# Pooling branch and three-branch attention, gated, merged, projected and normalised

A Trainium2 kernel in Tile, and a series of changes to it. Each change is traced through the code, then its result is given.

The weights stream through 314 units: trip `s` of the main loop loads unit `s + 6`, cuts unit `s + 3` into a float32r high part and remainder, and runs the matmuls of unit `s`. Most matmuls are three products (`mm3`) that recover the precision, and results collect in PSUM tiles of the tags `P`, `S` and `T`. When the last unit of a chunk that has a `post` is done, that `post`, save for the last chunk's, queues a generator on lane `e` or `c`; trips 6 and 20 queue `norms` on `e` and `pool_bands` on `a`, and generators already queued queue the rest on `a`, `c` and `b`; the lanes stand in the order `e`, `a`, `c`, `b`, and `advance()` at the end of each trip steps the front generator of each lane once, in that order. These generators evacuate PSUM, transpose, build keys and values, and run the softmax of `attend`. The large SBUF tiles share 46 slots of tag `B` and 8 of tag `H`, and the framework derives the waits between engines from the order in which the code writes and reads each tile.

## The inputs

The reference program's inputs, by name, type and shape:

~~~text
x: float32 [1, 256, 2048]
norm_w: float32 [1, 2048]
w_in: float32 [1, 2048, 9264]
pool_mix: float32 [1, 4, 256, 256]
pool_scale: float32 [1, 1024]
cmp_pe_k: float32 [1, 32, 128]
cmp_w1_k: float32 [1, 32, 128, 256]
cmp_w2_k: float32 [1, 256, 128]
cmp_pe_v: float32 [1, 32, 128]
cmp_w1_v: float32 [1, 32, 128, 256]
cmp_w2_v: float32 [1, 256, 128]
w_pool_out: float32 [1, 1024, 2048]
w_nsa_out: float32 [1, 2048, 2048]
w_merge: float32 [1, 2048, 4096]
b_merge: float32 [1, 4096]
w_out: float32 [1, 2048, 2048]
final_norm_w: float32 [2048]
~~~

## The kernel

This version passes the check below.

~~~python
import math
from collections import deque
import numpy as np
import concourse.bass as bass
import concourse.bacc as bacc
import concourse.tile as tile
from concourse import mybir
from concourse.bass_utils import run_bass_kernel_spmd
F32 = mybir.dt.float32
F32R = mybir.dt.float32r
AF = mybir.ActivationFunctionType
OP = mybir.AluOpType
AX = mybir.AxisListType
PSUM = bass.MemoryType.PSUM
D = 2048
S = 256
KT = D // 128
PW = 1024
NQ, NKV, GRP, HD = 16, 4, 4, 128
KVW = NKV * HD
CB, CS, CH = 32, 16, 256
NCMP = (S - CB) // CS + 1
WINDOWS = (2, 4, 8, 16)
EPS = 1e-6
NEG = -1e30
SCALE = HD ** -0.5
NBR = 3 * NQ
U0 = 0
GP0 = U0 + PW
Q0 = GP0 + PW
KC0 = Q0 + D
VC0 = KC0 + KVW
KS0 = VC0 + KVW
VS0 = KS0 + KVW
KW0 = VS0 + KVW
VW0 = KW0 + KVW
GN0 = VW0 + KVW
GB0 = GN0 + D
PCOLS = list(range(U0, U0 + PW)) + list(range(GP0, GP0 + PW)) + list(range(GB0, GB0 + NBR))
PCH = [(0, 420), (420, 840), (840, 1260), (1260, 1680), (1680, 2096)]
CONST = {}
_off = 0
for _n, _w in (("ident", 128), ("m0", 272), ("m1", 272), ("cos", 128), ("sin", 256), ("inval", 1),
               ("pair", 2), ("ccos", 64), ("csin", 128), ("psc", 8), ("pek", 32), ("pev", 32),
               ("w2k", 256), ("w2v", 256)):
    CONST[_n] = (_off, _off + _w)
    _off += _w
NCONST = _off + (_off % 2)
NB = 1056
def tables():
    half = HD // 2
    inv = (10000.0 ** (-np.arange(half, dtype=np.float64) / half)).astype(np.float32)
    def rot(pos):
        ang = (pos.astype(np.float32)[:, None] * inv[None, :]).astype(np.float64)
        return np.cos(ang).astype(np.float32), np.sin(ang).astype(np.float32)
    t = {}
    t["ident"] = np.eye(128, dtype=np.float32)
    q = np.arange(128)
    causal = np.where(q[None, :] <= q[:, None], 0.0, NEG).astype(np.float32)
    n = np.arange(16)
    end = n * CS + CB - 1
    cm = [np.where((end[None, :] <= (i * 128 + q)[:, None]) & (n < NCMP)[None, :], 0.0, NEG).astype(np.float32)
          for i in range(2)]
    t["m0"] = np.concatenate([cm[0], causal, causal], 1)
    t["m1"] = np.concatenate([cm[1], np.zeros((128, 256), np.float32)], 1)
    c, s = rot(np.arange(S))
    t["cos"] = np.concatenate([c[:128], c[128:]], 1)
    t["sin"] = np.concatenate([-s[:128], s[:128], -s[128:], s[128:]], 1)
    t["inval"] = (q < CB - 1).astype(np.float32)[:, None]
    rows = np.arange(128)
    g = (rows % 32) // 16
    t["pair"] = np.stack([g == 0, g == 1], 1).astype(np.float32)
    c, s = rot(np.arange(NCMP) * CS + CB - 1)
    c, s = np.repeat(c, NKV, 0), np.repeat(s, NKV, 0)
    pad = np.zeros((128 - NCMP * NKV, half), np.float32)
    t["ccos"] = np.concatenate([c, pad], 0)
    t["csin"] = np.concatenate([np.concatenate([-s, s], 1), np.concatenate([pad, pad], 1)], 0)
    tt = np.arange(S)
    band = np.zeros((128, 4, 384), np.float32)
    icnt = np.zeros((4, S), np.float32)
    for gi, w in enumerate(WINDOWS):
        cnt = np.minimum(tt + 1, w).astype(np.float32)
        m = ((tt[:, None] <= tt[None, :]) & (tt[:, None] > tt[None, :] - w)).astype(np.float32)
        m -= np.diag(cnt)
        band[:, gi, :256] = m[:128]
        band[:, gi, 256:] = m[128:, 128:]
        icnt[gi] = 1.0 / cnt
    t["band"] = band.reshape(128, 1536)
    t["icnt"] = np.ascontiguousarray(np.broadcast_to(icnt.reshape(1, 1024), (128, 1024)))
    return t
class Unit:
    def __init__(self, n, mm=None, pre=None, post=None):
        self.n, self.mm, self.pre, self.post = n, mm, pre, post
        self.off = 0
def units_of(kind, i):
    if kind == "mix":
        return 2
    return 4 if kind == "po" else 8
def chunk(kind, i=0):
    return [(kind, i, j) for j in range(units_of(kind, i))]
def plan():
    seq = []
    for c in (("p", 0), ("p", 1), ("p", 2), ("mix", 0), ("p", 3), ("p", 4), ("kc", 0), ("vc", 0)):
        seq += chunk(*c)
    for w, pair in (("w1k", ("ks", "kw")), ("w1v", ("vs", "vw"))):
        big = chunk(pair[0]) + chunk(pair[1])
        for j, u in enumerate(chunk(w)):
            seq += big[2 * j:2 * j + 2] + [u]
    for i in range(4):
        for kind in ("gn", "q", "m", "po"):
            seq += chunk(kind, i)
    for c in (("m", 4), ("m", 5), ("no", 0), ("no", 1), ("m", 6), ("no", 2), ("m", 7), ("no", 3)):
        seq += chunk(*c)
    for i in range(4):
        seq += chunk("wo", i)
    return seq
KVCOL = {"kc": KC0, "vc": VC0, "ks": KS0, "kw": KW0, "vs": VS0, "vw": VW0}
def columns(kind, i):
    if kind == "p":
        return PCOLS[PCH[i][0]:PCH[i][1]]
    if kind in KVCOL:
        return slice(KVCOL[kind], KVCOL[kind] + KVW)
    if kind == "q":
        return slice(Q0 + i * 512, Q0 + i * 512 + 512)
    if kind == "gn":
        return slice(GN0 + i * 512, GN0 + i * 512 + 512)
    return slice(i * 512, i * 512 + 512)
def width(kind, i):
    return PCH[i][1] - PCH[i][0] if kind == "p" else 512
SOURCE = {"m": "w_merge", "po": "w_pool_out", "no": "w_nsa_out", "wo": "w_out"}
def pack_weights(a):
    packed = {}
    for kind, i, j in plan():
        if j:
            continue
        if kind == "mix":
            m = a["pool_mix"].reshape(4, 2, 128, 256).transpose(2, 0, 1, 3).reshape(128, 2, 1024)
            w = m.transpose(1, 0, 2)
        elif kind in ("w1k", "w1v"):
            w = a["cmp_w1_k" if kind == "w1k" else "cmp_w1_v"].reshape(2, 8, 2, 128, CH).transpose(1, 3, 2, 0, 4)
        else:
            w = a[SOURCE.get(kind, "w_in")]
            w = w.reshape(w.shape[-2], w.shape[-1])[:, columns(kind, i)]
            w = w.reshape(w.shape[0] // 256, 2, 128, -1).transpose(0, 2, 1, 3)
        packed[kind, i] = np.ascontiguousarray(w).reshape(w.shape[0], -1)
    return np.concatenate([packed[kind, i][j] for kind, i, j in plan()])
def body(nc, tc, d, out):
    wts, xT, xn, cst, bic, nwt, bmr, fnw = (d[k] for k in ("wts", "xT", "xn", "cst", "bic", "nwt", "bmr", "fnw"))
    sb = tc.alloc_tile_pool(name="sb", bufs=1)
    cp = tc.alloc_tile_pool(name="cp", bufs=1)
    pp = tc.alloc_tile_pool(name="pp", bufs=1, space=PSUM)
    def blk(dt, name, shape=None):
        t = sb.tile([128, NB], dt, tag="B", bufs=NBLK, name=name)
        return t
    def half(dt, name):
        return sb.tile([128, 512], dt, tag="H", bufs=NHALF, name=name)
    def small(cols, name, bufs=4):
        return sb.tile([128, cols], F32, tag=f"s{cols}", bufs=bufs, name=name)
    def psum(tag, name):
        return pp.tile([128, 512], F32, tag=tag, bufs={"P": 4, "S": 2, "T": 2}[tag], name=name)
    mm, act, dve, pool = nc.tensor.matmul, nc.scalar.activation, nc.vector, nc.gpsimd
    def split(hi, lo, src, scale=None, eng=None):
        if scale is None:
            act(hi, src, AF.Copy)
            (eng or dve).tensor_tensor(lo, src, hi.bitcast(F32), op=OP.subtract)
        else:
            act(hi, src, AF.Copy, scale=scale)
            dve.scalar_tensor_tensor(lo, src, scale, hi.bitcast(F32), op0=OP.mult, op1=OP.subtract)
    def split4(parts, srcs):
        for (hi, lo), x in zip(parts, srcs):
            act(hi, x, AF.Copy)
        for (hi, lo), x in zip(parts, srcs):
            dve.tensor_tensor(lo, x, hi.bitcast(F32), op=OP.subtract)
    def mm3(o, ah, al, bh, bl, start, stop):
        mm(o, ah, bh, start=start, stop=False)
        mm(o, ah, bl, start=False, stop=False)
        mm(o, al, bh, start=False, stop=stop)
    nw = cp.tile([128, KT], F32, name="nw")
    nc.scalar.dma_start(nw, nwt)
    ct = cp.tile([128, NCONST], F32, name="ct")
    def C(name, *s):
        a, b = CONST[name]
        return ct[:, a:b]
    rstd = cp.tile([128, 2], F32, name="rstd")
    cosr = cp.tile([128, 2, 64], F32, name="cosr")
    sinr = cp.tile([128, 2, 2, 64], F32, name="sinr")
    gates = cp.tile([128, NQ, 2, 3], F32, name="gates")
    ss = cp.tile([128, 2, 2], F32, name="ss")
    ss2 = cp.tile([128, 2, 5], F32, name="ss2")
    lanes = {k: deque() for k in "eacb"}
    def later(lane, gen):
        lanes[lane].append(gen)
    def advance():
        for qd in lanes.values():
            if qd:
                try:
                    next(qd[0])
                except StopIteration:
                    qd.popleft()
    def rsqrt(r, v):
        t = small(2, "rt")[:, :v.shape[1]]
        act(r, v, AF.Sqrt)
        dve.reciprocal(r, r)
        dve.tensor_tensor(t, r, r, op=OP.mult)
        dve.tensor_tensor(t, t, v, op=OP.mult)
        dve.tensor_scalar(t, t, -0.5, 1.5, op0=OP.mult, op1=OP.add)
        dve.tensor_tensor(r, r, t, op=OP.mult)
    xh, xl = [], []
    def x_piece(j):
        st = half(F32, f"xs{j}")
        for o in range(0, 512, 256 if j == 0 else 512):
            w = 256 if j == 0 else 512
            nc.sync.dma_start(st[:, o:o + w], xT[j][:, o:o + w])
            if j == 0:
                unit_load(0, o // 256)
        if j % 2 == 0:
            xh.append(blk(F32R, f"xh{j}"))
            xl.append(blk(F32R, f"xl{j}"))
        return st
    def x_split(j, st, k):
        kt = 2 * j + k
        o = (kt % 4) * 256
        split(xh[kt // 4][:, o:o + 256], xl[kt // 4][:, o:o + 256], st[:, k * 256:k * 256 + 256],
              scale=nw[:, kt:kt + 1])
    def xs(kt, tok):
        o = (kt % 4) * 256 + tok * 128
        return xh[kt // 4][:, o:o + 128], xl[kt // 4][:, o:o + 128]
    xnt = []
    def norm_load(k):
        b = blk(F32, f"xn{k}")
        nc.sync.dma_start(b[:, :1024], xn[k // 2 * 128:k // 2 * 128 + 128, k % 2 * 1024:k % 2 * 1024 + 1024])
        xnt.append(b)
    def norms():
        for k in range(4):
            b = xnt[k][:, :1024]
            act(b, b, AF.Square, accum_out=ss[:, k // 2, k % 2:k % 2 + 1])
            yield
        xnt.clear()
        v = small(2, "rv")
        dve.tensor_reduce(v, ss, axis=AX.X, op=OP.add)
        dve.tensor_scalar(v, v, 1.0 / D, EPS, op0=OP.mult, op1=OP.add)
        yield
        rsqrt(rstd, v)
        yield
        for tok in range(2):
            r = rstd[:, tok:tok + 1]
            dve.tensor_scalar(cosr[:, tok], C("cos")[:, tok * 64:tok * 64 + 64], r, None, op0=OP.mult)
            dve.tensor_scalar(sinr[:, tok].rearrange("p a b -> p (a b)"),
                              C("sin")[:, tok * 128:tok * 128 + 128], r, None, op0=OP.mult)
    uh = [None, None]
    ul = [None, None]
    gpn = [None, None]
    mixw = []
    gpT = []
    yph, ypl = [], []
    poolc = {}
    def evac_p(i, ps):
        c0, c1 = PCH[i]
        for tok in range(2):
            r = rstd[:, tok:tok + 1]
            a, b = c0, min(c1, PW)
            if a < b:
                if uh[tok] is None:
                    uh[tok], ul[tok] = blk(F32R, f"uh{tok}"), blk(F32R, f"ul{tok}")
                split(uh[tok][:, a:b], ul[tok][:, a:b], ps[tok][:, :b - a], scale=r)
            a, b = max(c0, PW), min(c1, 2 * PW)
            if a < b:
                if gpn[tok] is None:
                    gpn[tok] = blk(F32, f"gpn{tok}")
                act(gpn[tok][:, a - PW:b - PW], ps[tok][:, a - c0:b - c0], AF.Silu, scale=r)
            a, b = 2 * PW, c1
            if a < b:
                act(gates[:, :, tok, :], ps[tok][:, a - c0:b - c0].rearrange("p (h b) -> p h b", b=3),
                    AF.Sigmoid, scale=r)
            if tok == 0:
                yield
        if i == 2:
            later("a", pool_sums())
        if i == 4:
            later("a", pool_mix())
    plh, pll = [], []
    bt = []
    def pool_load():
        bt.extend(blk(F32, f"bt{k}") for k in range(3))
        for k, w in enumerate((1024, 512, 1024)):
            nc.sync.dma_start(bt[k][:, :w], bic[k][:, :w])
    def pool_bands():
        r1 = blk(F32R, "r1")
        r2 = blk(F32R, "r2")
        act(r1[:, :1024], bt[0][:, :1024], AF.Copy)
        act(r2[:, :512], bt[1][:, :512], AF.Copy)
        bt[:2] = [r1, r2]
        yield
    def pool_sums():
        r1, r2, ic = bt
        bt.clear()
        yield
        for j in range(8):
            g = j // 2
            ps = psum("T", f"pp{j}")[:, :256]
            c = slice(j * 128, j * 128 + 128)
            mm(ps, uh[0][:, c], r1[:, g * 256:g * 256 + 256], start=True, stop=False)
            mm(ps, ul[0][:, c], r1[:, g * 256:g * 256 + 256], start=False, stop=False)
            mm(ps[:, 128:], uh[1][:, c], r2[:, g * 128:g * 128 + 128], start=False, stop=False)
            mm(ps[:, 128:], ul[1][:, c], r2[:, g * 128:g * 128 + 128], start=False, stop=True)
            t = half(F32, f"pt{j}")[:, :256]
            dve.tensor_tensor(t, ps, ic[:, g * 256:g * 256 + 256], op=OP.mult)
            if j % 4 == 0:
                plh.append(blk(F32R, f"plh{j}"))
                pll.append(blk(F32R, f"pll{j}"))
            o = slice((j % 4) * 256, (j % 4) * 256 + 256)
            split(plh[-1][:, o], pll[-1][:, o], t, eng=pool)
            yield
    def pool_mix():
        yield
        for j in range(8):
            ps = psum("T", f"gt{j}")
            for tok in range(2):
                nc.tensor.transpose(ps[:, tok * 128:tok * 128 + 128], gpn[tok][:, j * 128:j * 128 + 128], C("ident"))
            if j % 4 == 0:
                gpT.append(blk(F32, f"gpT{j}"))
            act(gpT[-1][:, (j % 4) * 256:(j % 4) * 256 + 256], ps[:, :256], AF.Copy, scale=C("psc")[:, j:j + 1])
            if j % 2:
                yield
        for j in range(8):
            g, dt = divmod(j, 2)
            ps = psum("T", f"mz{j}")[:, :256]
            for c2 in range(2):
                k = g * 2 + c2
                wh, wl = mixw[k // 4]
                o = (k % 4) * 256 + dt * 128
                ah, al = wh[:, o:o + 128], wl[:, o:o + 128]
                o = (k % 4) * 256
                mm3(ps, ah, al, plh[k // 4][:, o:o + 256], pll[k // 4][:, o:o + 256], c2 == 0, c2 == 1)
            t = half(F32, f"yt{j}")[:, :256]
            o = slice((j % 4) * 256, (j % 4) * 256 + 256)
            dve.tensor_tensor(t, ps, gpT[j // 4][:, o], op=OP.mult)
            if j % 4 == 0:
                yph.append(blk(F32R, f"yph{j}"))
                ypl.append(blk(F32R, f"ypl{j}"))
            split(yph[-1][:, o], ypl[-1][:, o], t, eng=pool)
            yield
    KTt = [blk(F32R, f"KT{h}") for h in range(NKV)]
    Vt = {}
    cst_ = {}
    vstk = cp.tile([96, NKV, 128], F32R, name="vstk")
    def kth(h, a, b):
        return KTt[h][:, a:b], KTt[h][:, 528 + a:528 + b]
    def rope(ps, tok, name):
        a, b = half(F32, name + "a"), half(F32, name + "b")
        v = ps.rearrange("p (h e c) -> p h e c", h=4, e=2)
        bv = b.rearrange("p (h e c) -> p h e c", h=4, e=2)
        cb = cosr[:, tok][:, None, :].to_broadcast([128, 8, 64])
        dve.tensor_tensor(a.rearrange("p (h c) -> p h c", c=64), ps.rearrange("p (h c) -> p h c", c=64), cb, op=OP.mult)
        for e in range(2):
            sbv = sinr[:, tok, e][:, None, :].to_broadcast([128, 4, 64])
            dve.tensor_tensor(bv[:, :, e], v[:, :, 1 - e], sbv, op=OP.mult)
        pool.tensor_tensor(a, a, b, op=OP.add)
        return a
    def evac_ck(kind, ps):
        nat = []
        for tok in range(2):
            t = half(F32, f"{kind}n{tok}")
            act(t, ps[tok], AF.Copy, scale=rstd[:, tok:tok + 1])
            nat.append(t)
            if tok == 0:
                yield
        later("c", comp_in(kind, nat))
    def comp_in(kind, nat):
        A = [blk(F32, f"{kind}A{i}") for i in range(2)]
        st = [blk(F32R, f"{kind}S{i}") for i in range(4)]
        cst_[kind] = st
        pe = C("pek" if kind == "kc" else "pev")
        for tok in range(2):
            ps = psum("T", f"{kind}t{tok}")
            for h in range(4):
                nc.tensor.transpose(ps[:, h * 128:h * 128 + 128], nat[tok][:, h * 128:h * 128 + 128], C("ident"))
            yield
            pv = ps.rearrange("p (h j r) -> p h j r", h=4, r=16)
            for w in range(2):
                j0, j1 = (0, 8 - tok) if w == 0 else (1 - tok, 8)
                n0 = tok * 8 + j0 - w
                o = A[w][:, :960].rearrange("p (r n h) -> p h n r", r=16, h=4)
                for h in range(4):
                    dve.tensor_tensor(o[:, h, n0:n0 + j1 - j0, :], pv[:, h, j0:j1, :],
                                      pe[:, w * 16:w * 16 + 16][:, None, :].to_broadcast([128, j1 - j0, 16]), op=OP.add)
            yield
        for w in range(2):
            for hf in range(2):
                s = st[w * 2 + hf][:, :960].rearrange("p (r m) -> p r m", m=120)
                a = A[w][:, hf * 480:hf * 480 + 480].rearrange("p (r m) -> p r m", m=60)
                split(s[:, :, :60], s[:, :, 60:], a, eng=pool)
            yield
    def mm_w1(kind, j, ps, hl):
        wh, wl = hl
        st = cst_["kc" if kind == "w1k" else "vc"]
        for k in range(2):
            r = 2 * j + k
            for w in range(2):
                s = st[w * 2 + r // 8][:, (r % 8) * 120:(r % 8) * 120 + 120]
                o = k * 512 + w * 256
                mm(ps[:120, :256], s, wh[:, o:o + 256], start=(r == 0 and w == 0), stop=False)
                mm(ps[:120, :256], s, wl[:, o:o + 256], start=False, stop=(r == 15 and w == 1))
    def comp_out(kind, ps):
        sfx = kind[-1]
        t = half(F32, f"c{sfx}o")
        act(t[:120, :256], ps[:120, :256], AF.Copy)
        yield
        yield
        pt = psum("T", f"c{sfx}t")
        for f in range(2):
            nc.tensor.transpose(pt[:, f * 120:f * 120 + 120], t[:120, f * 128:f * 128 + 128], C("ident")[:120, :120])
        pv = pt[:, :240].rearrange("p (f a m) -> p f a m", f=2, a=2)
        t1 = half(F32, f"c{sfx}1")
        h1 = t1[:, :120].rearrange("p (f m) -> p f m", f=2)
        act(h1, pv[:, :, 0], AF.Copy)
        dve.tensor_tensor(h1, pv[:, :, 1], h1, op=OP.add)
        yield
        w2 = C("w2" + sfx)
        if sfx == "k":
            act(h1, h1, AF.Silu)
            yield
            yield
            po = psum("T", "cko")
            for f in range(2):
                mm(po[:60, :128], h1[:, f], w2[:, f * 128:f * 128 + 128], start=f == 0, stop=f == 1)
            kr = half(F32, "ckr")
            x = po[:60, :128]
            cb = C("ccos")[:60, None, :].to_broadcast([60, 2, 64])
            dve.tensor_tensor(kr[:60, :128].rearrange("p (e c) -> p e c", e=2), x.rearrange("p (e c) -> p e c", e=2), cb,
                              op=OP.mult)
            for e in range(2):
                dve.tensor_tensor(kr[:60, 128 + e * 64:192 + e * 64], x[:, 64 - e * 64:128 - e * 64],
                                  C("csin")[:60, e * 64:e * 64 + 64], op=OP.mult)
            dve.tensor_tensor(kr[:60, :128], kr[:60, :128], kr[:60, 128:256], op=OP.add)
            yield
            yield
            pt = psum("T", "ckT")
            nc.tensor.transpose(pt[:, :60], kr[:60, :128], C("ident")[:60, :60])
            pv = pt[:, :60].rearrange("p (n h) -> p h n", h=4)
            split4([kth(h, 0, 15) for h in range(4)], [pv[:, h] for h in range(4)])
            for h in range(4):
                hi, lo = kth(h, 15, 16)
                dve.memset(hi.bitcast(F32), 0.0)
                dve.memset(lo.bitcast(F32), 0.0)
            yield
        else:
            hv = half(F32, "cvh")
            hs = blk(F32, "cvs")
            hvv = hv[:, :120].rearrange("p (f n h) -> p f n h", f=2, h=4)
            act(hv[:, :120].rearrange("p (f m) -> p f m", f=2), h1, AF.Silu)
            hsv = hs[:, :768].rearrange("p (f h c n) -> p f h c n", f=2, h=4, n=16)
            dve.memset(hs[:, :768], 0.0)
            for f in range(2):
                for h in range(4):
                    dve.tensor_copy(hsv[:, f, h, :, :15], hvv[:, f, :, h][:, None, :].to_broadcast([128, 6, 15]))
            yield
            yield
            po = psum("T", "cvo")
            for h in range(4):
                for f in range(2):
                    mm(po[:96, h * 128:h * 128 + 128], hs[:, f * 384 + h * 96:f * 384 + h * 96 + 96],
                       w2[:, f * 128:f * 128 + 128], start=f == 0, stop=f == 1)
            vf = vstk.rearrange("p h e -> p (h e)")
            act(vf, po[:96], AF.Copy)
            dve.tensor_tensor(vf[32:64], po[32:64], vf[32:64].bitcast(F32), op=OP.subtract)
            yield
    def evac_k(kind, ps):
        b = 0 if kind == "ks" else 1
        rot = []
        for tok in range(2):
            rot.append(rope(ps[tok], tok, f"{kind}r{tok}"))
            if tok == 0:
                yield
        later("a", keys(kind, b, rot))
    def keys(kind, b, rot):
        yield
        for tok in range(2):
            pt = psum("T", f"{kind}T{tok}")
            for h in range(4):
                nc.tensor.transpose(pt[:, h * 128:h * 128 + 128], rot[tok][:, h * 128:h * 128 + 128], C("ident"))
            a = 16 + tok * 256 + b * 128
            split4([kth(h, a, a + 128) for h in range(4)], [pt[:, h * 128:h * 128 + 128] for h in range(4)])
            if tok == 0:
                yield
    def evac_v(kind, ps):
        b = 0 if kind == "vs" else 1
        for tok in range(2):
            t = Vt[tok, b] = blk(F32R, f"V{tok}{b}")
            split(t[:, :512], t[:, 512:1024], ps[tok], scale=rstd[:, tok:tok + 1])
            if tok == 0:
                yield
    qTt, gnT = {}, {}
    def evac_q(i, ps):
        rot = []
        for tok in range(2):
            rot.append(rope(ps[tok], tok, f"q{i}r{tok}"))
            if tok == 0:
                yield
        later("a", queries(i, rot))
    def queries(i, rot):
        yield
        qTt[i] = (blk(F32R, f"qh{i}"), blk(F32R, f"ql{i}"))
        for tok in range(2):
            pt = psum("T", f"qT{i}{tok}")
            for h in range(4):
                nc.tensor.transpose(pt[:, h * 128:h * 128 + 128], rot[tok][:, h * 128:h * 128 + 128], C("ident"))
            hi, lo = (x[:, :1024].rearrange("p (h t) -> p h t", h=4)[:, :, tok * 128:tok * 128 + 128] for x in qTt[i])
            split(hi, lo, pt.rearrange("p (h t) -> p h t", h=4))
            if tok == 0:
                yield
        for pr in range(2):
            later("b", attend(i, pr))
    def evac_gn(i, ps):
        nat = []
        for tok in range(2):
            t = half(F32, f"gn{i}{tok}")
            act(t, ps[tok], AF.Silu, scale=rstd[:, tok:tok + 1])
            nat.append(t)
            if tok == 0:
                yield
        later("a", gate_t(i, nat))
    def gate_t(i, nat):
        yield
        gnT[i] = blk(F32, f"gnT{i}")
        for tok in range(2):
            pt = psum("T", f"gT{i}{tok}")
            for h in range(4):
                nc.tensor.transpose(pt[:, h * 128:h * 128 + 128], nat[tok][:, h * 128:h * 128 + 128], C("ident"))
            act(gnT[i][:, :1024].rearrange("p (h t) -> p h t", h=4)[:, :, tok * 128:tok * 128 + 128],
                pt.rearrange("p (h t) -> p h t", h=4), AF.Copy)
            yield
    yTt = {}
    def attend(hk, pr):
        nm = f"{hk}{pr}"
        Cn = small(192, f"Cn{nm}", bufs=2)
        Cv = Cn.rearrange("p (i c g n) -> p i c g n", i=2, c=3, g=2)
        P1h, P1l, P0 = blk(F32R, f"P1h{nm}"), blk(F32R, f"P1l{nm}"), blk(F32R, f"P0{nm}")
        v1h, v1l = (x[:, :1024].rearrange("p (k g q) -> p k g q", k=4, g=2) for x in (P1h, P1l))
        v0h, v0l = (P0[:, a:a + 512].rearrange("p (k g q) -> p k g q", k=2, g=2) for a in (0, 512))
        qh, ql = qTt[hk]
        Ss, cfs = {}, {}
        SC = ((0, 0, 272, 0, C("m0")), (1, 0, 272, 272, C("m1")), (1, 272, 528, 544, C("m0")[:, 16:]))
        def scores(g, js):
            hd = pr * 2 + g
            if g not in Ss:
                Ss[g] = blk(F32, f"S{nm}{g}")
            Sg = Ss[g]
            for j in js:
                tok, a, b, o, m = SC[j]
                ps = psum("S", f"S{nm}{g}{j}")[:, :b - a]
                qo = hd * 256 + tok * 128
                kh, kl = kth(hk, a, b)
                mm3(ps, qh[:, qo:qo + 128], ql[:, qo:qo + 128], kh, kl, True, True)
                dve.tensor_tensor(Sg[:, o:o + b - a], ps, m, op=OP.add)
        def probs(g):
            Sg = Ss[g]
            mx = small(6, f"mx{nm}{g}")
            sm = small(6, f"sm{nm}{g}")
            dve.tensor_reduce(mx[:, 1:3], Sg[:, 16:272].rearrange("p (b k) -> p b k", b=2), axis=AX.X, op=OP.max)
            t1 = Sg[:, 288:800].rearrange("p (k b c) -> p b k c", k=2, b=2)
            dve.tensor_reduce(mx[:, 4:6], t1, axis=AX.XY, op=OP.max)
            cc = Sg[:, :544].rearrange("p (i c) -> p i c", i=2)[:, :, :16]
            dve.tensor_reduce(mx.rearrange("p (i b) -> p i b", i=2)[:, :, 0], cc, axis=AX.X, op=OP.max)
            dve.tensor_scalar(mx, mx, -1e29, -SCALE, op0=OP.max, op1=OP.mult)
            cfs[g] = mx, sm
        def expo(g):
            Sg = Ss[g]
            mx, sm = cfs[g]
            for i in range(2):
                for b in range(3):
                    k = i * 3 + b
                    s = part(Sg, i, b)
                    act(s, s, AF.Exp, bias=mx[:, k:k + 1], scale=SCALE, accum_out=sm[:, k:k + 1])
        def part(Sg, i, b):
            if b == 0:
                return Sg[:, i * 272:i * 272 + 16]
            if i == 0:
                return Sg[:, b * 128 - 112:b * 128 + 16]
            return Sg[:, 288:800].rearrange("p (k b c) -> p b k c", k=2, b=2)[:, b - 1]
        def weigh(g):
            Sg, sm = Ss[g], cfs[g][1]
            dve.tensor_tensor(sm[:, 0:1], sm[:, 0:1], C("inval"), op=OP.add)
            dve.reciprocal(sm, sm)
            dve.tensor_tensor(sm, sm, gates[:, hk * 4 + pr * 2 + g].rearrange("p i b -> p (i b)"), op=OP.mult)
            for i in range(2):
                dve.tensor_scalar(Cv[:, i, :, g], part(Sg, i, 0)[:, None, :].to_broadcast([128, 3, 16]),
                                  sm[:, i * 3:i * 3 + 1], None, op0=OP.mult)
                for b in range(1, 3):
                    s = part(Sg, i, b)
                    dve.tensor_scalar(s, s, sm[:, i * 3 + b:i * 3 + b + 1], None, op0=OP.mult)
        def turn1(g):
            Sg = Ss[g]
            p1 = psum("T", f"p1{nm}{g}")
            for k in range(4):
                nc.tensor.transpose(p1[:, k * 128:k * 128 + 128], Sg[:, 288 + k * 128:416 + k * 128], C("ident"))
            split(v1h[:, :, g], v1l[:, :, g], p1.rearrange("p (k q) -> p k q", k=4))
        def turn0(g):
            Sg = Ss[g]
            p0 = psum("T", f"p0{nm}{g}")
            for k in range(2):
                nc.tensor.transpose(p0[:, k * 128:k * 128 + 128], Sg[:, 16 + k * 128:144 + k * 128], C("ident"))
            split(v0h[:, :, g], v0l[:, :, g], p0[:, :256].rearrange("p (k q) -> p k q", k=2))
        yield
        scores(0, (0, 1))
        yield
        scores(0, (2,))
        probs(0)
        yield
        expo(0)
        yield
        weigh(0)
        scores(1, (0, 1))
        yield
        scores(1, (2,))
        probs(1)
        turn1(0)
        yield
        expo(1)
        turn0(0)
        yield
        weigh(1)
        yield
        turn1(1)
        yield
        turn0(1)
        pc = psum("T", f"pc{nm}")
        for i in range(2):
            nc.tensor.transpose(pc[:96, i * 128:i * 128 + 128], Cn[:, i * 96:i * 96 + 96], C("ident"))
        Pc = half(F32R, f"Pc{nm}")
        Pv = Pc[:96].rearrange("p (i g q) -> p i g q", i=2, g=2)
        pcv = pc[:96, :256].rearrange("p (i q) -> p i q", i=2)
        for g in range(2):
            act(Pv[:, :, g], pcv, AF.Copy, scale=C("pair")[:96, g:g + 1])
            dve.scalar_tensor_tensor(Pv[64:96, :, g], pcv[64:96], C("pair")[64:96, g:g + 1],
                                     Pv[64:96, :, g].bitcast(F32), op0=OP.mult, op1=OP.subtract)
        yield
        po = psum("S", f"po{nm}")
        pov = po.rearrange("p (g t) -> p g t", g=2)
        hs = slice(hk * 128, hk * 128 + 128)
        hs2 = slice(512 + hk * 128, 640 + hk * 128)
        for i in range(2):
            o = pov[:, :, i * 128:i * 128 + 128]
            mm(o, vstk[:, hk], Pv[:, i], start=True, stop=False)
            n = 2 * (i + 1)
            vh, vl = (v0h, v0l) if i == 0 else (v1h, v1l)
            for k in range(n):
                V = Vt[k // 2, k % 2]
                mm3(o, V[:, hs], V[:, hs2], vh[:, k], vl[:, k], False, k == n - 1)
        yield
        if pr == 0:
            yTt[hk] = (blk(F32R, f"yh{hk}"), blk(F32R, f"yl{hk}"))
        t = half(F32, f"y{nm}")
        cs = slice(pr * 512, pr * 512 + 512)
        dve.tensor_tensor(t, po, gnT[hk][:, cs], op=OP.mult)
        split(yTt[hk][0][:, cs], yTt[hk][1][:, cs], t, eng=pool)
    gm = {}
    merged = {}
    mh, ml = [], []
    bbt = {}
    def load_bias(i):
        bbt[i] = half(F32, f"bb{i}")
        nc.sync.dma_start(bbt[i], bmr[:, i * 512:i * 512 + 512].to_broadcast([128, 512]))
    def evac_m(i, ps):
        bb = bbt.pop(i)
        gm[i] = blk(F32, f"gm{i}")
        for tok in range(2):
            t = gm[i][:, tok * 512:tok * 512 + 512]
            dve.scalar_tensor_tensor(t, ps[tok], rstd[:, tok:tok + 1], bb, op0=OP.mult, op1=OP.add)
            act(t, t, AF.Sigmoid)
            if tok == 0:
                yield
    def evac_po(i, ps):
        g = gm.pop(i)
        for tok in range(2):
            if i % 2 == 0:
                merged[tok, i // 2] = blk(F32, f"mg{tok}{i}")
            dve.tensor_tensor(merged[tok, i // 2][:, (i % 2) * 512:(i % 2) * 512 + 512], ps[tok],
                              g[:, tok * 512:tok * 512 + 512], op=OP.mult)
            if tok == 0:
                yield
    def evac_no(i, ps):
        g = gm.pop(4 + i)
        for tok in range(2):
            t = g[:, tok * 512:tok * 512 + 512]
            m = merged[tok, i // 2][:, (i % 2) * 512:(i % 2) * 512 + 512]
            dve.tensor_tensor(t, ps[tok], t, op=OP.mult)
            pool.tensor_tensor(m, m, t, op=OP.add)
            if tok == 0:
                yield
        later("a", merge_t(i))
    def merge_t(i):
        yield
        mh.append(blk(F32R, f"mh{i}"))
        ml.append(blk(F32R, f"ml{i}"))
        for tok in range(2):
            m = merged[tok, i // 2]
            pt = psum("T", f"mT{i}{tok}")
            for h in range(4):
                o = (i % 2) * 512 + h * 128
                nc.tensor.transpose(pt[:, h * 128:h * 128 + 128], m[:, o:o + 128], C("ident"))
            hi, lo = (x[i][:, :1024].rearrange("p (h t) -> p h t", h=4)[:, :, tok * 128:tok * 128 + 128] for x in (mh, ml))
            split(hi, lo, pt.rearrange("p (h t) -> p h t", h=4))
            if tok == 0:
                yield
    fn = []
    ot = {}
    xrt = {}
    vs_ = {}
    def load_res(i):
        if not fn:
            act(small(1, "warm"), rstd[:, :1], AF.Sqrt)
            for k in range(2):
                f = blk(F32, f"fn{k}")
                nc.sync.dma_start(f[:, :1024], fnw[:, k * 1024:k * 1024 + 1024].to_broadcast([128, 1024]))
                fn.append(f)
        xrt[i] = blk(F32, f"xr{i}")
        nc.sync.dma_start(xrt[i][:, :1024].rearrange("p (t c) -> p t c", t=2),
                          xn.rearrange("(t p) c -> p t c", p=128)[:, :, i * 512:i * 512 + 512])
    def residual(i, tok, ps, a, b, eng):
        if (tok, i // 2) not in ot:
            ot[tok, i // 2] = blk(F32, f"ot{tok}{i}")
        c = slice((i % 2) * 512 + a, (i % 2) * 512 + b)
        o = ot[tok, i // 2][:, c]
        xr = xrt[i][:, tok * 512 + a:tok * 512 + b]
        k = 4 if a else i
        dve.tensor_tensor(xr, ps, xr, op=OP.add)
        act(o, xr, AF.Square, accum_out=ss2[:, tok, k:k + 1])
        eng.tensor_tensor(o, xr, fn[i // 2][:, c], op=OP.mult)
    def evac_wo(i, ps):
        for tok in range(2):
            residual(i, tok, ps[tok], 0, 512, pool)
            if tok == 0:
                yield
    def begin(tok, n):
        v = vs_[tok] = small(1, f"fv{tok}")
        dve.tensor_reduce(v, ss2[:, tok, :n], axis=AX.X, op=OP.add)
        dve.tensor_scalar(v, v, 1.0 / D, EPS, op0=OP.mult, op1=OP.add)
    def finish(tok, n):
        v, r = vs_[tok], small(1, f"fr{tok}")
        dve.tensor_scalar(v, ss2[:, tok, n:n + 1], 1.0 / D, v, op0=OP.mult, op1=OP.add)
        rsqrt(r, v)
        rows = slice(tok * 128, tok * 128 + 128)
        o = ot[tok, 0][:, :1024]
        dve.tensor_scalar(o, o, r, None, op0=OP.mult)
        nc.sync.dma_start(out[rows, :1024], o)
        o = ot[tok, 1][:, :1024]
        act(o[:, :512], o[:, :512], AF.Copy, scale=r)
        dve.tensor_scalar(o[:, 512:], o[:, 512:], r, None, op0=OP.mult)
        nc.sync.dma_start(out[rows, 1024:], o)
    def act_of(kind, kt, tok):
        if kind == "po":
            h, l, k = yph[kt // 4], ypl[kt // 4], kt % 4
        elif kind == "no":
            (h, l), k = yTt[kt // 4], kt % 4
        elif kind == "wo":
            h, l, k = mh[kt // 4], ml[kt // 4], kt % 4
        else:
            return xs(kt, tok)
        o = k * 256 + tok * 128
        return h[:, o:o + 128], l[:, o:o + 128]
    def chunk_units(kind, i):
        w = width(kind, i)
        nk = 8 if kind == "po" else 16
        last = kind == "wo" and i == 3
        ps = {}
        held = []
        def mm_tok(j, hl, k, tok, a=0, b=w):
            wh, wl = hl
            if (tok, a) not in ps:
                ps[tok, a] = psum("P", f"{kind}{i}{tok}{a}")
            kt = 2 * j + k
            ah, al = act_of(kind, kt, tok)
            mm3(ps[tok, a][:, :b - a], ah, al, wh[:, k * w + a:k * w + b], wl[:, k * w + a:k * w + b],
                kt == 0, kt == nk - 1)
        def mk(j):
            def f(hl):
                for k in range(2):
                    for tok in range(1 if last else 2):
                        mm_tok(j, hl, k, tok)
                if last:
                    held.append((j, hl))
            return f
        evac = {"p": evac_p, "q": evac_q, "gn": evac_gn, "m": evac_m, "po": evac_po, "no": evac_no, "wo": evac_wo}
        def post():
            if last:
                begin(0, 3)
                residual(3, 0, ps[0, 0], 0, 512, dve)
                finish(0, 3)
                for a in (0, 256):
                    for j, hl in held:
                        for k in range(2):
                            mm_tok(j, hl, k, 1, a, a + 256)
                    residual(3, 1, ps[1, a][:, :256], a, a + 256, dve)
                    if a == 0:
                        begin(1, 4)
                finish(1, 4)
                return
            p = [ps[t, 0][:, :w] for t in range(2)]
            if kind in evac:
                later("e", evac[kind](i, p))
            else:
                later("e", (evac_ck if kind in ("kc", "vc") else evac_k if kind in ("ks", "kw") else evac_v)(kind, p))
        pre = {"m": load_bias, "wo": load_res}.get(kind)
        n = units_of(kind, i)
        return [Unit(2 * w, mk(j), pre if j == 2 else None, post if j == n - 1 else None) for j in range(n)]
    def w1_units(kind):
        box = []
        def mk(j):
            def f(hl):
                if not box:
                    box.append(psum("S", kind))
                mm_w1(kind, j, box[0], hl)
            return f
        def post():
            later("c", comp_out(kind, box[0]))
        return [Unit(1024, mk(j), None, post if j == 7 else None) for j in range(8)]
    made = {}
    units = []
    for kind, i, j in plan():
        if (kind, i) not in made:
            if kind == "mix":
                made[kind, i] = [Unit(1024, mixw.append) for _ in range(2)]
            elif kind in ("w1k", "w1v"):
                made[kind, i] = w1_units(kind)
            else:
                made[kind, i] = chunk_units(kind, i)
        units.append(made[kind, i][j])
        units[-1].i = i
    off = 0
    for u in units:
        u.off = off
        off += 128 * u.n
    N = len(units)
    raw, hl, xst = {}, {}, {}
    def unit_load(s, k=None):
        u = units[s]
        if s not in raw:
            raw[s] = blk(F32, f"w{s}")
        c = slice(0, u.n) if k is None else slice(k * u.n // 2, (k + 1) * u.n // 2)
        nc.sync.dma_start(raw[s][:, c], wts[u.off:u.off + 128 * u.n].rearrange("(p n) -> p n", p=128)[:, c])
    def load(s):
        if s >= N:
            return
        if s < 8:
            xst[s] = x_piece(s)
        if s:
            unit_load(s)
        if s == 2:
            nc.scalar.dma_start(ct, cst)
        if 9 <= s < 13:
            norm_load(s - 9)
        if s == 18:
            pool_load()
        if units[s].pre:
            units[s].pre(units[s].i)
    def cut(s):
        if s >= N:
            return
        u = units[s]
        h, l = blk(F32R, f"h{s}"), blk(F32R, f"l{s}")
        r = raw.pop(s)
        n = u.n // 2
        if s < 8:
            st = xst.pop(s)
            for k in range(2):
                x_split(s, st, k)
                if s == 0:
                    split(h[:, k * n:k * n + n], l[:, k * n:k * n + n], r[:, k * n:k * n + n])
        if s:
            split(h[:, :u.n], l[:, :u.n], r[:, :u.n])
        hl[s] = (h, l)
    for s in range(AHEAD):
        load(s)
    for s in range(CUT):
        cut(s)
    for s in range(N):
        load(s + AHEAD)
        cut(s + CUT)
        u = units[s]
        u.mm(hl.pop(s))
        if s == 6:
            later("e", norms())
        if s == 20:
            later("a", pool_bands())
        if u.post:
            u.post()
        advance()
    assert not any(lanes.values()), "work left over"
    for p in (pp, cp, sb):
        p.release()
NBLK = 46
NHALF = 8
AHEAD = 6
CUT = 3
def build():
    nc = bacc.Bacc("TRN2", target_bir_lowering=False, num_devices=1, dynamic_dma_scratch_size=1024)
    return nc
def kernel(**inputs):
    a = {k: np.asarray(v) for k, v in inputs.items()}
    t = tables()
    x = a["x"].reshape(S, D)
    arrays = {}
    arrays["wts"] = pack_weights(a)
    arrays["xT"] = np.ascontiguousarray(x.T.reshape(8, 2, 128, S).transpose(0, 2, 1, 3)).reshape(8, 128, 512)
    arrays["xn"] = np.ascontiguousarray(x)
    t["psc"] = np.ascontiguousarray(a["pool_scale"].reshape(8, 128).T)
    t["pek"] = np.ascontiguousarray(a["cmp_pe_k"].reshape(CB, HD).T)
    t["pev"] = np.ascontiguousarray(a["cmp_pe_v"].reshape(CB, HD).T)
    t["w2k"] = np.ascontiguousarray(a["cmp_w2_k"].reshape(2, 128, HD).transpose(1, 0, 2)).reshape(128, 256)
    t["w2v"] = np.ascontiguousarray(a["cmp_w2_v"].reshape(2, 128, HD).transpose(1, 0, 2)).reshape(128, 256)
    cst = np.zeros((128, NCONST), np.float32)
    for k, (lo, hi) in CONST.items():
        cst[:, lo:hi] = t[k]
    arrays["cst"] = cst
    band = t["band"].reshape(128, 4, 384)
    bic = np.zeros((3, 128, 1024), np.float32)
    bic[0] = band[:, :, :256].reshape(128, 1024)
    bic[1, :, :512] = band[:, :, 256:].reshape(128, 512)
    bic[2] = t["icnt"]
    arrays["bic"] = bic
    arrays["nwt"] = np.ascontiguousarray(a["norm_w"].reshape(KT, 128).T)
    arrays["bmr"] = np.ascontiguousarray(a["b_merge"].reshape(1, 2 * D))
    arrays["fnw"] = np.ascontiguousarray(a["final_norm_w"].reshape(1, D))
    nc = build()
    d = {k: nc.dram_tensor(k, v.shape, F32, kind="ExternalInput").ap() for k, v in arrays.items()}
    out = nc.dram_tensor("out", (S, D), F32, kind="ExternalOutput").ap()
    with tile.TileContext(nc) as tc:
        with tc.manual_schedule():
            body(nc, tc, d, out)
    r = run_bass_kernel_spmd(nc, [arrays], core_ids=[0])
    return r.results[0]["out"].reshape(1, S, D)
~~~

## The check

Each version is built for the chip and then run in the instruction-level simulator with its race detector on. The run must end, and the outputs must be finite and agree with the reference within bounds. A version can fail by a data race (a PSUM bank conflict among them), a semaphore race, a deadlock, NaN or inf, wrong values, a read of memory that it has not written, or a refusal by the build. The simulator fills memory that was never written with NaN and refuses most reads of bytes that still belong to an earlier tile. Tile gives a tile its slot at its first write; tiles of one tag take their slots in the order in which the code first writes them, while other ready work may be reordered; a deadlock over slots is found when the kernel is built.

## Change 1, to the kernel above

~~~diff
--- before.py
+++ after.py
@@ -312,7 +312,6 @@
             split(plh[-1][:, o], pll[-1][:, o], t, eng=pool)
             yield
     def pool_mix():
-        yield
         for j in range(8):
             ps = psum("T", f"gt{j}")
             for tok in range(2):
@@ -405,7 +404,6 @@
         sfx = kind[-1]
         t = half(F32, f"c{sfx}o")
         act(t[:120, :256], ps[:120, :256], AF.Copy)
-        yield
         yield
         pt = psum("T", f"c{sfx}t")
         for f in range(2):
~~~

The change removes the opening `yield` of `pool_mix` and one of the two `yield`s after the first copy in `comp_out`, so both generators trace their later work one step sooner. Two things are to be checked: whether `gpn`, `mixw`, `plh` and `pll` are written before `pool_mix` reads them, and whether the `T` and `H` slots still free up in the new order of first writes.

`plan()` puts `mix` at units 24 and 25 and the last `p` chunk at units 34 to 41. `evac_p(4)` steps at trips 41 and 42, writes the last `gpn` columns of both tokens, and only then calls `later("a", pool_mix())`; lane `a` starts it in the same `advance()`. `mixw.append` ran at trips 24 and 25, and `pool_sums` filled `plh` and `pll` over trips 25 to 32. Every operand is written in code order before `pool_mix` reads it, so each reader is ordered behind its writer.

`pool_mix` now transposes at trips 42 to 45 and mixes at 46 to 53, and each `gt` and `mz` tile is read out within its step. `comp_in` alone holds a `T` tile over a `yield`, for `kc` at 50 to 51 and 52 to 53 and, after `pool_mix`, for `vc` at 58 to 61, so at most two `T` tiles are open for two slots. `comp_out` opens and closes its transpose tile within trip 82, after `keys` has closed its own. Around these steps at most three of eight `H` tiles are open, so every first write finds a slot whose readers precede it.

Verdict: it passes the check.

Result: the version passed the check.

## Change 2, to the kernel above

~~~diff
--- before.py
+++ after.py
@@ -420,7 +420,6 @@
         if sfx == "k":
             act(h1, h1, AF.Silu)
             yield
-            yield
             po = psum("T", "cko")
             for f in range(2):
                 mm(po[:60, :128], h1[:, f], w2[:, f * 128:f * 128 + 128], start=f == 0, stop=f == 1)
@@ -433,7 +432,6 @@
                 dve.tensor_tensor(kr[:60, 128 + e * 64:192 + e * 64], x[:, 64 - e * 64:128 - e * 64],
                                   C("csin")[:60, e * 64:e * 64 + 64], op=OP.mult)
             dve.tensor_tensor(kr[:60, :128], kr[:60, :128], kr[:60, 128:256], op=OP.add)
-            yield
             yield
             pt = psum("T", "ckT")
             nc.tensor.transpose(pt[:, :60], kr[:60, :128], C("ident")[:60, :60])
~~~

The change drops one `yield` before the `cko` matmuls and one before the `ckT` transpose in the key branch of `comp_out`. Two things are to be checked: whether `h1` and `kr` are complete before the tensor engine reads them without the extra step, and whether the `T` and `H` tiles of `comp_out` still get slots without a circular wait against the other lanes.

The last `w1k` unit is unit 81, so `comp_out` copies `t` at trip 81, builds `h1` at 83 and traces `act(h1, h1, AF.Silu)` at 84. The `cko` matmuls now stand at trip 85, one step after that write. The three products into `kr` and the closing add are traced at 85, and the `ckT` transpose at 86. A `yield` carries no synchronisation: the tensor engine's reads follow the writes in the code, and the framework orders each such pair, with a semaphore wait where one is needed. Both tiles are complete when they are read.

For the slots, `cko` is read by the `kr` products in its own step, and `ckT` by `split4` in its own step. `keys` for `kw` uses `T` at trips 82 and 83; lane `a` is then empty until trip 114, and lane `b` until 124. One `T` tile is therefore open at a time for two slots. `t` closes at 83, before `h1` opens, so at most two of this generator's `H` tiles are open, and no lane waits on it for a slot.

Verdict: it passes the check.

Result: the version passed the check.

## Change 3, on top of change 1

~~~diff
--- before.py
+++ after.py
@@ -166,11 +166,6 @@
         else:
             act(hi, src, AF.Copy, scale=scale)
             dve.scalar_tensor_tensor(lo, src, scale, hi.bitcast(F32), op0=OP.mult, op1=OP.subtract)
-    def split4(parts, srcs):
-        for (hi, lo), x in zip(parts, srcs):
-            act(hi, x, AF.Copy)
-        for (hi, lo), x in zip(parts, srcs):
-            dve.tensor_tensor(lo, x, hi.bitcast(F32), op=OP.subtract)
     def mm3(o, ah, al, bh, bl, start, stop):
         mm(o, ah, bh, start=start, stop=False)
         mm(o, ah, bl, start=False, stop=False)
@@ -234,14 +229,13 @@
         for k in range(4):
             b = xnt[k][:, :1024]
             act(b, b, AF.Square, accum_out=ss[:, k // 2, k % 2:k % 2 + 1])
-            yield
+            if k < 3:
+                yield
         xnt.clear()
         v = small(2, "rv")
         dve.tensor_reduce(v, ss, axis=AX.X, op=OP.add)
         dve.tensor_scalar(v, v, 1.0 / D, EPS, op0=OP.mult, op1=OP.add)
-        yield
         rsqrt(rstd, v)
-        yield
         for tok in range(2):
             r = rstd[:, tok:tok + 1]
             dve.tensor_scalar(cosr[:, tok], C("cos")[:, tok * 64:tok * 64 + 64], r, None, op0=OP.mult)
@@ -284,16 +278,13 @@
         bt.extend(blk(F32, f"bt{k}") for k in range(3))
         for k, w in enumerate((1024, 512, 1024)):
             nc.sync.dma_start(bt[k][:, :w], bic[k][:, :w])
-    def pool_bands():
+    def pool_sums():
+        b1, b2, ic = bt
+        bt.clear()
         r1 = blk(F32R, "r1")
         r2 = blk(F32R, "r2")
-        act(r1[:, :1024], bt[0][:, :1024], AF.Copy)
-        act(r2[:, :512], bt[1][:, :512], AF.Copy)
-        bt[:2] = [r1, r2]
-        yield
-    def pool_sums():
-        r1, r2, ic = bt
-        bt.clear()
+        act(r1[:, :1024], b1[:, :1024], AF.Copy)
+        act(r2[:, :512], b2[:, :512], AF.Copy)
         yield
         for j in range(8):
             g = j // 2
@@ -418,7 +409,6 @@
         if sfx == "k":
             act(h1, h1, AF.Silu)
             yield
-            yield
             po = psum("T", "cko")
             for f in range(2):
                 mm(po[:60, :128], h1[:, f], w2[:, f * 128:f * 128 + 128], start=f == 0, stop=f == 1)
@@ -432,12 +422,12 @@
                                   C("csin")[:60, e * 64:e * 64 + 64], op=OP.mult)
             dve.tensor_tensor(kr[:60, :128], kr[:60, :128], kr[:60, 128:256], op=OP.add)
             yield
-            yield
             pt = psum("T", "ckT")
             nc.tensor.transpose(pt[:, :60], kr[:60, :128], C("ident")[:60, :60])
             pv = pt[:, :60].rearrange("p (n h) -> p h n", h=4)
-            split4([kth(h, 0, 15) for h in range(4)], [pv[:, h] for h in range(4)])
             for h in range(4):
+                hi, lo = kth(h, 0, 15)
+                split(hi, lo, pv[:, h])
                 hi, lo = kth(h, 15, 16)
                 dve.memset(hi.bitcast(F32), 0.0)
                 dve.memset(lo.bitcast(F32), 0.0)
@@ -453,7 +443,6 @@
                 for h in range(4):
                     dve.tensor_copy(hsv[:, f, h, :, :15], hvv[:, f, :, h][:, None, :].to_broadcast([128, 6, 15]))
             yield
-            yield
             po = psum("T", "cvo")
             for h in range(4):
                 for f in range(2):
@@ -478,9 +467,10 @@
             for h in range(4):
                 nc.tensor.transpose(pt[:, h * 128:h * 128 + 128], rot[tok][:, h * 128:h * 128 + 128], C("ident"))
             a = 16 + tok * 256 + b * 128
-            split4([kth(h, a, a + 128) for h in range(4)], [pt[:, h * 128:h * 128 + 128] for h in range(4)])
-            if tok == 0:
-                yield
+            for h in range(4):
+                hi, lo = kth(h, a, a + 128)
+                split(hi, lo, pt[:, h * 128:h * 128 + 128])
+            yield
     def evac_v(kind, ps):
         b = 0 if kind == "vs" else 1
         for tok in range(2):
@@ -561,15 +551,12 @@
             cc = Sg[:, :544].rearrange("p (i c) -> p i c", i=2)[:, :, :16]
             dve.tensor_reduce(mx.rearrange("p (i b) -> p i b", i=2)[:, :, 0], cc, axis=AX.X, op=OP.max)
             dve.tensor_scalar(mx, mx, -1e29, -SCALE, op0=OP.max, op1=OP.mult)
-            cfs[g] = mx, sm
-        def expo(g):
-            Sg = Ss[g]
-            mx, sm = cfs[g]
             for i in range(2):
                 for b in range(3):
                     k = i * 3 + b
                     s = part(Sg, i, b)
                     act(s, s, AF.Exp, bias=mx[:, k:k + 1], scale=SCALE, accum_out=sm[:, k:k + 1])
+            cfs[g] = sm
         def part(Sg, i, b):
             if b == 0:
                 return Sg[:, i * 272:i * 272 + 16]
@@ -577,7 +564,7 @@
                 return Sg[:, b * 128 - 112:b * 128 + 16]
             return Sg[:, 288:800].rearrange("p (k b c) -> p b k c", k=2, b=2)[:, b - 1]
         def weigh(g):
-            Sg, sm = Ss[g], cfs[g][1]
+            Sg, sm = Ss[g], cfs[g]
             dve.tensor_tensor(sm[:, 0:1], sm[:, 0:1], C("inval"), op=OP.add)
             dve.reciprocal(sm, sm)
             dve.tensor_tensor(sm, sm, gates[:, hk * 4 + pr * 2 + g].rearrange("p i b -> p (i b)"), op=OP.mult)
@@ -599,29 +586,27 @@
             for k in range(2):
                 nc.tensor.transpose(p0[:, k * 128:k * 128 + 128], Sg[:, 16 + k * 128:144 + k * 128], C("ident"))
             split(v0h[:, :, g], v0l[:, :, g], p0[:, :256].rearrange("p (k q) -> p k q", k=2))
-        yield
         scores(0, (0, 1))
         yield
         scores(0, (2,))
         probs(0)
         yield
-        expo(0)
-        yield
+        scores(1, (0, 1))
         weigh(0)
-        scores(1, (0, 1))
         yield
         scores(1, (2,))
         probs(1)
+        yield
         turn1(0)
         yield
-        expo(1)
         turn0(0)
-        yield
         weigh(1)
         yield
+        yield
         turn1(1)
         yield
         turn0(1)
+        yield
         pc = psum("T", f"pc{nm}")
         for i in range(2):
             nc.tensor.transpose(pc[:96, i * 128:i * 128 + 128], Cn[:, i * 96:i * 96 + 96], C("ident"))
@@ -846,8 +831,8 @@
             unit_load(s)
         if s == 2:
             nc.scalar.dma_start(ct, cst)
-        if 9 <= s < 13:
-            norm_load(s - 9)
+        if 8 <= s < 12:
+            norm_load(s - 8)
         if s == 18:
             pool_load()
         if units[s].pre:
@@ -877,10 +862,8 @@
         cut(s + CUT)
         u = units[s]
         u.mm(hl.pop(s))
-        if s == 6:
+        if s == 5:
             later("e", norms())
-        if s == 20:
-            later("a", pool_bands())
         if u.post:
             u.post()
         advance()
~~~

The change inlines `split4`, moves the work of `expo` into `probs` and that of `pool_bands` into `pool_sums`, moves the norm loads and `norms` one unit earlier, and re-spaces the steps of several generators. Two things are to be checked: whether `norms` finds four `xnt` tiles and writes `rstd` before `evac_p` reads it, and whether `B` slots suffice with `r1` and `r2` first written in `pool_sums`.

`load(s + AHEAD)` reaches units 8 to 11 at trips 2 to 5, so `norm_load` has appended four tiles to `xnt` when trip 5 queues `norms`. Its squares run at trips 5, 6, 7 and 8, and the last step goes straight on through `rsqrt(rstd, v)` to `cosr` and `sinr`. The first `p` chunk ends at unit 7, so `evac_p(0)` joins lane `e` behind `norms` and takes its first step at trip 9. `rstd` is written before that read.

`evac_p(2)` finishes at trip 24 and queues `pool_sums`, which starts there; the three `bt` tiles were loaded at trip 12. Open `B` tiles then are 3 raw units, 8 cut halves with unit 24 kept in `mixw`, 8 of `xh` and `xl`, 4 of `uh` and `ul`, 2 `gpn`, 3 `bt`, and `r1` and `r2`: 30 of 46. Both copies give float32r tiles before the first matmul at trip 25. In `attend`, `probs` itself now runs the exponentials that fill `sm`, ahead of `weigh` for each `g`.

Verdict: it passes the check.

Result: the version passed the check.

## Change 4, to the kernel above

~~~diff
--- before.py
+++ after.py
@@ -438,8 +438,9 @@
             pt = psum("T", "ckT")
             nc.tensor.transpose(pt[:, :60], kr[:60, :128], C("ident")[:60, :60])
             pv = pt[:, :60].rearrange("p (n h) -> p h n", h=4)
-            split4([kth(h, 0, 15) for h in range(4)], [pv[:, h] for h in range(4)])
             for h in range(4):
+                hi, lo = kth(h, 0, 15)
+                split(hi, lo, pv[:, h])
                 hi, lo = kth(h, 15, 16)
                 dve.memset(hi.bitcast(F32), 0.0)
                 dve.memset(lo.bitcast(F32), 0.0)
@@ -455,7 +456,6 @@
                 for h in range(4):
                     dve.tensor_copy(hsv[:, f, h, :, :15], hvv[:, f, :, h][:, None, :].to_broadcast([128, 6, 15]))
             yield
-            yield
             po = psum("T", "cvo")
             for h in range(4):
                 for f in range(2):
@@ -480,9 +480,10 @@
             for h in range(4):
                 nc.tensor.transpose(pt[:, h * 128:h * 128 + 128], rot[tok][:, h * 128:h * 128 + 128], C("ident"))
             a = 16 + tok * 256 + b * 128
-            split4([kth(h, a, a + 128) for h in range(4)], [pt[:, h * 128:h * 128 + 128] for h in range(4)])
-            if tok == 0:
-                yield
+            for h in range(4):
+                hi, lo = kth(h, a, a + 128)
+                split(hi, lo, pt[:, h * 128:h * 128 + 128])
+            yield
     def evac_v(kind, ps):
         b = 0 if kind == "vs" else 1
         for tok in range(2):
~~~

The change replaces `split4` calls by per-head `split` loops, drops a `yield` before the `cvo` matmuls, and makes `keys` yield after both tokens. Two things are to be checked: whether every `KTt` column is written before `scores` reads it, and whether lane `a`, with the added step in `keys`, still fills `yph` and `ypl` before the `po` units read them.

`scores` reads columns 0 to 272 or 272 to 528 of `KTt[h]`, and the same span from 528 on for the remainder. `keys` for `ks` writes 16 to 144 and 272 to 400 at trips 70 and 71; for `kw` it writes 144 to 272 and 400 to 528 at 82 and 83. `comp_out` writes 0 to 15 by `split` and column 15 by `memset` at 88. Each `split` fills both parts, taking one PSUM tensor and one SBUF tensor; the Trainium skill, "PSUM — Partial Sum Buffer", allows a VectorE instruction one PSUM input. The first `scores` is traced at trip 125, so all 528 columns precede it.

In lane `a`, `pool_mix` is queued at trip 42 and fills `yph` and `ypl` by 54. The longer `keys` runs occupy 69 to 72 and 81 to 84, after it, and `po` starts at unit 130. `hs` is written at trip 108, one step before the `cvo` matmuls read it at 109, and that pair is ordered by its tracked dependency.

Verdict: it passes the check.

Result: the version passed the check.

## Change 5, on top of change 3

~~~diff
--- before.py
+++ after.py
@@ -303,6 +303,7 @@
             split(plh[-1][:, o], pll[-1][:, o], t, eng=pool)
             yield
     def pool_mix():
+        yield
         for j in range(8):
             ps = psum("T", f"gt{j}")
             for tok in range(2):
@@ -395,6 +396,7 @@
         sfx = kind[-1]
         t = half(F32, f"c{sfx}o")
         act(t[:120, :256], ps[:120, :256], AF.Copy)
+        yield
         yield
         pt = psum("T", f"c{sfx}t")
         for f in range(2):
@@ -551,12 +553,15 @@
             cc = Sg[:, :544].rearrange("p (i c) -> p i c", i=2)[:, :, :16]
             dve.tensor_reduce(mx.rearrange("p (i b) -> p i b", i=2)[:, :, 0], cc, axis=AX.X, op=OP.max)
             dve.tensor_scalar(mx, mx, -1e29, -SCALE, op0=OP.max, op1=OP.mult)
+            cfs[g] = mx, sm
+        def expo(g):
+            Sg = Ss[g]
+            mx, sm = cfs[g]
             for i in range(2):
                 for b in range(3):
                     k = i * 3 + b
                     s = part(Sg, i, b)
                     act(s, s, AF.Exp, bias=mx[:, k:k + 1], scale=SCALE, accum_out=sm[:, k:k + 1])
-            cfs[g] = sm
         def part(Sg, i, b):
             if b == 0:
                 return Sg[:, i * 272:i * 272 + 16]
@@ -564,7 +569,7 @@
                 return Sg[:, b * 128 - 112:b * 128 + 16]
             return Sg[:, 288:800].rearrange("p (k b c) -> p b k c", k=2, b=2)[:, b - 1]
         def weigh(g):
-            Sg, sm = Ss[g], cfs[g]
+            Sg, sm = Ss[g], cfs[g][1]
             dve.tensor_tensor(sm[:, 0:1], sm[:, 0:1], C("inval"), op=OP.add)
             dve.reciprocal(sm, sm)
             dve.tensor_tensor(sm, sm, gates[:, hk * 4 + pr * 2 + g].rearrange("p i b -> p (i b)"), op=OP.mult)
@@ -586,6 +591,7 @@
             for k in range(2):
                 nc.tensor.transpose(p0[:, k * 128:k * 128 + 128], Sg[:, 16 + k * 128:144 + k * 128], C("ident"))
             split(v0h[:, :, g], v0l[:, :, g], p0[:, :256].rearrange("p (k q) -> p k q", k=2))
+        yield
         scores(0, (0, 1))
         yield
         scores(0, (2,))
@@ -862,7 +868,7 @@
         cut(s + CUT)
         u = units[s]
         u.mm(hl.pop(s))
-        if s == 5:
+        if s == 9:
             later("e", norms())
         if u.post:
             u.post()
~~~

The change moves the exponentials from `probs` into a function `expo`, adds opening `yield`s to `pool_mix` and `attend` and another `yield` in `comp_out`, and queues `norms` at unit 9. Two things are to be checked: whether `attend` runs the exponentials that write `sm` before `weigh` reads it, and whether `norms` writes `rstd` before `evac_p` reads it in lane `e`.

`probs` now ends at `cfs[g] = mx, sm`, and the six `AF.Exp` calls whose `accum_out` fills `sm` stand in `expo`. The steps of `attend` lead from `probs(0)` by `scores(1, (0, 1))` to `weigh(0)`, and from `probs(1)` by `turn1(0)` and `turn0(0)` to `weigh(1)`; none of them is `expo`. `weigh` opens by reading `sm[:, 0:1]`, which is unwritten there. That is a fault, but `attend` takes its first step at trip 124.

The second place comes far earlier. The first `p` chunk ends at unit 7, so its `post` puts `evac_p(0)` into lane `e` at trip 7. `norms` joins that lane at trip 9, so `evac_p(0)` is at the front and steps at trips 7 and 8. Its first instruction is the `act` in `split` with `scale=r`, where `r` is `rstd[:, tok:tok + 1]`. The only writer of `rstd` is `rsqrt(rstd, v)` in `norms`, traced at trip 12, and that later write is ordered behind the read. ScalarE therefore scales by `rstd` bytes that were never written.

Verdict: it reads memory that it has not written, or goes out of bounds.

Result: the version read memory that it had not written, or went out of bounds.

~~~text
RuntimeError: Attempt to read data for sbuf tensor rstd_69 (id: 8) accessed memory that's uninitialized
~~~

## Change 6, on top of change 4

~~~diff
--- before.py
+++ after.py
@@ -420,7 +420,6 @@
         if sfx == "k":
             act(h1, h1, AF.Silu)
             yield
-            yield
             po = psum("T", "cko")
             for f in range(2):
                 mm(po[:60, :128], h1[:, f], w2[:, f * 128:f * 128 + 128], start=f == 0, stop=f == 1)
@@ -433,7 +432,6 @@
                 dve.tensor_tensor(kr[:60, 128 + e * 64:192 + e * 64], x[:, 64 - e * 64:128 - e * 64],
                                   C("csin")[:60, e * 64:e * 64 + 64], op=OP.mult)
             dve.tensor_tensor(kr[:60, :128], kr[:60, :128], kr[:60, 128:256], op=OP.add)
-            yield
             yield
             pt = psum("T", "ckT")
             nc.tensor.transpose(pt[:, :60], kr[:60, :128], C("ident")[:60, :60])
@@ -580,7 +578,7 @@
                 return Sg[:, b * 128 - 112:b * 128 + 16]
             return Sg[:, 288:800].rearrange("p (k b c) -> p b k c", k=2, b=2)[:, b - 1]
         def weigh(g):
-            Sg, sm = Ss[g], cfs[g][1]
+            Sg, sm = Ss[g], cfs[g]
             dve.tensor_tensor(sm[:, 0:1], sm[:, 0:1], C("inval"), op=OP.add)
             dve.reciprocal(sm, sm)
             dve.tensor_tensor(sm, sm, gates[:, hk * 4 + pr * 2 + g].rearrange("p i b -> p (i b)"), op=OP.mult)
@@ -602,7 +600,6 @@
             for k in range(2):
                 nc.tensor.transpose(p0[:, k * 128:k * 128 + 128], Sg[:, 16 + k * 128:144 + k * 128], C("ident"))
             split(v0h[:, :, g], v0l[:, :, g], p0[:, :256].rearrange("p (k q) -> p k q", k=2))
-        yield
         scores(0, (0, 1))
         yield
         scores(0, (2,))
@@ -625,6 +622,7 @@
         turn1(1)
         yield
         turn0(1)
+        yield
         pc = psum("T", f"pc{nm}")
         for i in range(2):
             nc.tensor.transpose(pc[:96, i * 128:i * 128 + 128], Cn[:, i * 96:i * 96 + 96], C("ident"))
@@ -849,8 +847,8 @@
             unit_load(s)
         if s == 2:
             nc.scalar.dma_start(ct, cst)
-        if 9 <= s < 13:
-            norm_load(s - 9)
+        if 8 <= s < 12:
+            norm_load(s - 8)
         if s == 18:
             pool_load()
         if units[s].pre:
@@ -880,10 +878,8 @@
         cut(s + CUT)
         u = units[s]
         u.mm(hl.pop(s))
-        if s == 6:
+        if s == 9:
             later("e", norms())
-        if s == 20:
-            later("a", pool_bands())
         if u.post:
             u.post()
         advance()
~~~

The change makes `weigh` read `cfs[g]` whole, shifts `yield`s in `comp_out` and `attend`, loads the norm tiles one unit earlier, queues `norms` at unit 9 and no longer queues `pool_bands`. Two things are to be checked: whether `cfs[g]` as `probs` stores it is the tile `weigh` slices, and whether `norms` writes `rstd` before `evac_p` reads it.

`probs` stores `cfs[g] = mx, sm`, a pair, while `weigh` now binds the pair to `sm` and slices `sm[:, 0:1]`. A tuple cannot be sliced that way, but `weigh(0)` is reached only after `attend` starts at trip 124. For the norm, `evac_p(0)` is queued at trip 7 and steps at 7 and 8, while `norms` enters lane `e` at trip 9. That read of `rstd` precedes its write, a fault that shows only when the built program runs.

The build meets a third place before either. `pool_load` fills `bt` with three `blk(F32, ...)` tiles. The step that turned the first two into float32r, `bt[:2] = [r1, r2]` in `pool_bands`, is no longer queued. `evac_p(2)` ends at trip 24 and queues `pool_sums`, whose first step takes `r1, r2, ic = bt`. At trip 25 it traces `mm(ps, uh[0][:, c], r1[:, g * 256:g * 256 + 256], start=True, stop=False)`. There `uh[0]` is `F32R` and `r1` is plain `F32`, and a matmul may not mix the two formats, so tracing stops there.

Verdict: the build refuses it.

Result: the version was refused by the build.

~~~text
AssertionError: matmul: lhsT has dtype dt.float32r and rhs dt.float32; when either input is float32 or float32r both must have the same dtype (the compiler back end fails NEFF generation with NCC_IBIR034 "Mixing of 32-bit and non-32-bit Matmult inputs not supported"); tensor_copy one operand into a tile of the other's dtype
  line 927, in kernel: body(nc, tc, d, out)
  line 885, in body: advance()
  line 197, in advance: next(qd[0])
  line 302, in pool_sums: mm(ps, uh[0][:, c], r1[:, g * 256:g * 256 + 256], start=True, stop=False)
~~~
